# Feed-forward weight combinations S1 and S3 moved from GpSimd to VectorE in both feed-forward blocks

A Trainium2 kernel in raw Bass, reviewed for correctness before it was run.

## The reference

~~~python
import math
import jax, jax.numpy as jnp
from jax import lax
import numpy as np
D_MODEL = 1024
BATCH = 1
SEQ = 512
DEPTH = 1
DEC_BATCH = 1
DEC_SEQ = 64
PAST_LEN = 512
CHUNK = 64
N_META = 16
QBLOCK = 128
EPS = 1e-6
D_SSM = 2 * D_MODEL
SSM_HEAD_DIM = 64
SSM_HEADS = D_SSM // SSM_HEAD_DIM
SSM_GROUPS = 8
SSM_HPG = SSM_HEADS // SSM_GROUPS
D_STATE = 128
CONV_W = 4
D_CONV = D_SSM + 2 * SSM_GROUPS * D_STATE
ATTN_HEADS = 16
ATTN_HEAD_DIM = 64
D_ATTN = ATTN_HEADS * ATTN_HEAD_DIM
D_FF = 2816
OFF_XBC = D_SSM
OFF_DT = OFF_XBC + D_CONV
OFF_Q = OFF_DT + SSM_HEADS
OFF_K = OFF_Q + D_ATTN
OFF_V = OFF_K + D_ATTN
OFF_F = OFF_V + D_ATTN
OFF_GS = OFF_F + ATTN_HEADS
OFF_GA = OFF_GS + D_MODEL
D_IN_PROJ = OFF_GA + D_MODEL
kernel_name = 'fox_ssd_gated_hybrid_stream'
def rmsnorm(x, g):
    xf = x.astype(jnp.float32)
    y = xf * lax.rsqrt(jnp.mean(xf * xf, axis=-1, keepdims=True) + EPS)
    return (y * g.astype(jnp.float32)).astype(x.dtype)
def swiglu(x, w_in, w_out):
    a, b = jnp.split(x @ w_in, 2, axis=-1)
    return (jax.nn.silu(a) * b) @ w_out
def pad_time(a, front, back):
    cfg = [(0, 0)] * a.ndim
    cfg[1] = (front, back)
    return jnp.pad(a, cfg)
def causal_conv(xbc, hist, w, b):
    L = xbc.shape[1]
    xp = jnp.concatenate([hist.astype(xbc.dtype), xbc], axis=1)
    out = b + w[0] * xp[:, 0:L]
    for j in range(1, CONV_W):
        out = out + w[j] * xp[:, j:j + L]
    return jax.nn.silu(out), xp[:, -(CONV_W - 1):]
def ssd_chunked(x, dt, a, bmat, cmat, init):
    b, L = x.shape[:2]
    nc = L // CHUNK
    xd = (x * dt[..., None]).reshape(b, nc, CHUNK, SSM_GROUPS, SSM_HPG, SSM_HEAD_DIM)
    adt = (a * dt).reshape(b, nc, CHUNK, SSM_GROUPS, SSM_HPG)
    a_cs = jnp.cumsum(jnp.moveaxis(adt, 2, -1), axis=-1)
    bc = bmat.reshape(b, nc, CHUNK, SSM_GROUPS, D_STATE)
    cc = cmat.reshape(b, nc, CHUNK, SSM_GROUPS, D_STATE)
    seg = a_cs[..., :, None] - a_cs[..., None, :]
    causal = jnp.tril(jnp.ones((CHUNK, CHUNK), bool))
    ldec = jnp.exp(jnp.where(causal, seg, -jnp.inf))
    cb = jnp.einsum('bclgn,bcsgn->bcgls', cc, bc)
    y_diag = jnp.einsum('bcgls,bcgrls,bcsgrp->bclgrp', cb, ldec, xd)
    decay_st = jnp.exp(a_cs[..., -1:] - a_cs)
    st = jnp.einsum('bcsgn,bcgrs,bcsgrp->bcgrpn', bc, decay_st, xd)
    chunk_dec = jnp.exp(a_cs[..., -1])
    def step(carry, inp):
        s_c, d_c = inp
        return carry * d_c[..., None, None] + s_c, carry
    init_g = init.astype(jnp.float32).reshape(b, SSM_GROUPS, SSM_HPG, SSM_HEAD_DIM, D_STATE)
    final, prev = lax.scan(step, init_g, (jnp.moveaxis(st, 1, 0), jnp.moveaxis(chunk_dec, 1, 0)))
    prev = jnp.moveaxis(prev, 0, 1)
    y_off = jnp.einsum('bclgn,bcgrpn,bcgrl->bclgrp', cc, prev, jnp.exp(a_cs))
    y = (y_diag + y_off).reshape(b, L, SSM_HEADS, SSM_HEAD_DIM)
    return y, final.reshape(b, SSM_HEADS, SSM_HEAD_DIM, D_STATE)
def ssm_branch(z, xbc, dt_raw, conv_hist, ssm_init, front, back, lw):
    b, L = z.shape[:2]
    f32 = jnp.float32
    xbc, conv_state = causal_conv(xbc, conv_hist, lw['conv_w'], lw['conv_b'])
    xs, bm, cm = jnp.split(xbc, [D_SSM, D_SSM + SSM_GROUPS * D_STATE], axis=-1)
    xs = xs.reshape(b, L, SSM_HEADS, SSM_HEAD_DIM).astype(f32)
    bm = bm.reshape(b, L, SSM_GROUPS, D_STATE).astype(f32)
    cm = cm.reshape(b, L, SSM_GROUPS, D_STATE).astype(f32)
    dt = jax.nn.softplus(dt_raw.astype(f32) + lw['dt_bias'].astype(f32))
    a = -jnp.exp(lw['a_log'].astype(f32))
    y, final = ssd_chunked(pad_time(xs, front, back), pad_time(dt, front, back), a,
                           pad_time(bm, front, back), pad_time(cm, front, back), ssm_init)
    y = y[:, front:front + L] + lw['d_skip'].astype(f32)[:, None] * xs
    y = y.reshape(b, L, D_SSM) * jax.nn.silu(z.astype(f32))
    yg = y.reshape(b, L, SSM_GROUPS, D_SSM // SSM_GROUPS)
    yg = yg * lax.rsqrt(jnp.mean(yg * yg, axis=-1, keepdims=True) + EPS)
    y = yg.reshape(b, L, D_SSM) * lw['ssm_norm'].astype(f32)
    return y.astype(z.dtype), conv_state, final.astype(z.dtype)
def fox_attend(q, k, v, cq, ck, q_pos, k_pos):
    b, Lq = q.shape[:2]
    nb = -(-Lq // QBLOCK)
    pad = nb * QBLOCK - Lq
    qb = jnp.moveaxis(pad_time(q, 0, pad).reshape(b, nb, QBLOCK, ATTN_HEADS, ATTN_HEAD_DIM), 1, 0)
    cqb = jnp.moveaxis(pad_time(cq, 0, pad).reshape(b, nb, QBLOCK, ATTN_HEADS), 1, 0)
    pb = jnp.pad(q_pos, (0, pad), mode='edge').reshape(nb, QBLOCK)
    ckh = jnp.moveaxis(ck, 1, 2)
    scale = ATTN_HEAD_DIM ** -0.5
    def block(args):
        qi, cqi, pi = args
        s = jnp.einsum('bqhd,bkhd->bhqk', qi, k, preferred_element_type=jnp.float32) * scale
        s = s + jnp.moveaxis(cqi, 1, 2)[..., None] - ckh[:, :, None, :]
        s = jnp.where(k_pos[None, :] <= pi[:, None], s, -jnp.inf)
        p = jax.nn.softmax(s, axis=-1)
        return jnp.einsum('bhqk,bkhd->bqhd', p.astype(v.dtype), v)
    out = lax.map(block, (qb, cqb, pb))
    return jnp.moveaxis(out, 0, 1).reshape(b, nb * QBLOCK, ATTN_HEADS, ATTN_HEAD_DIM)[:, :Lq]
def pre_mix(h, lw):
    h = h + 0.5 * swiglu(rmsnorm(h, lw['norm_ffn1']), lw['ffn1_w_in'], lw['ffn1_w_out'])
    return h, rmsnorm(h, lw['norm_mix'])
def split_kvf(p, f_bias):
    b, L = p.shape[:2]
    k, v, f = jnp.split(p, [D_ATTN, 2 * D_ATTN], axis=-1)
    logf = jax.nn.log_sigmoid(f.astype(jnp.float32) + f_bias.astype(jnp.float32))
    return (k.reshape(b, L, ATTN_HEADS, ATTN_HEAD_DIM), v.reshape(b, L, ATTN_HEADS, ATTN_HEAD_DIM), logf)
def empty_history(b, dtype):
    return (jnp.zeros((b, CONV_W - 1, D_CONV), dtype),
            jnp.zeros((b, SSM_HEADS, SSM_HEAD_DIM, D_STATE), jnp.float32),
            jnp.zeros((b, 0, ATTN_HEADS, ATTN_HEAD_DIM), dtype),
            jnp.zeros((b, 0, ATTN_HEADS, ATTN_HEAD_DIM), dtype),
            jnp.zeros((b, 0, ATTN_HEADS), jnp.float32))
def layer(h, lw, conv_hist, ssm_init, k_pre, v_pre, logf_pre, front, back):
    b, L = h.shape[:2]
    h, u = pre_mix(h, lw)
    proj = u @ lw['w_in']
    z, xbc, dt_raw, q, kvf, g_ssm, g_attn = jnp.split(proj, [OFF_XBC, OFF_DT, OFF_Q, OFF_K, OFF_GS, OFF_GA], axis=-1)
    k, v, logf = split_kvf(kvf, lw['f_bias'])
    q = q.reshape(b, L, ATTN_HEADS, ATTN_HEAD_DIM)
    o_ssm, conv_state, ssm_state = ssm_branch(z, xbc, dt_raw, conv_hist, ssm_init, front, back, lw)
    P = k_pre.shape[1]
    k_all = jnp.concatenate([k_pre.astype(k.dtype), k], axis=1)
    v_all = jnp.concatenate([v_pre.astype(v.dtype), v], axis=1)
    c_all = jnp.cumsum(jnp.concatenate([logf_pre.astype(jnp.float32), logf], axis=1), axis=1)
    o_attn = fox_attend(q, k_all, v_all, c_all[:, P:], c_all, P + jnp.arange(L), jnp.arange(P + L))
    merged = (jax.nn.sigmoid(g_ssm) * (o_ssm @ lw['w_br_ssm'])
              + jax.nn.sigmoid(g_attn) * (o_attn.reshape(b, L, D_ATTN) @ lw['w_br_attn']))
    h = h + merged @ lw['w_out']
    h = h + 0.5 * swiglu(rmsnorm(h, lw['norm_ffn2']), lw['ffn2_w_in'], lw['ffn2_w_out'])
    return h, k, v, logf, ssm_state, conv_state
def setup_inputs(seed: int = 0) -> dict:
    key = jax.random.key(seed)
    ks = jax.random.split(key, 27)
    f32 = jnp.float32
    def nrm(k, shape, scale=1.0):
        return jax.random.normal(k, shape, f32) * scale
    def gain(k, shape):
        return 1.0 + 0.02 * jax.random.normal(k, shape, f32)
    dt0 = jnp.exp(jax.random.uniform(ks[15], (DEPTH, SSM_HEADS), f32, math.log(1e-3), math.log(1e-1)))
    return {
        'x_prompt': nrm(ks[0], (BATCH, SEQ, D_MODEL)),
        'x_sample': nrm(ks[1], (DEC_BATCH, DEC_SEQ, D_MODEL)),
        'cache_k': nrm(ks[2], (DEPTH, DEC_BATCH, PAST_LEN, ATTN_HEADS, ATTN_HEAD_DIM)),
        'cache_v': nrm(ks[3], (DEPTH, DEC_BATCH, PAST_LEN, ATTN_HEADS, ATTN_HEAD_DIM)),
        'cache_logf': jax.nn.log_sigmoid(2.0 + nrm(ks[4], (DEPTH, DEC_BATCH, PAST_LEN, ATTN_HEADS))),
        'state_ssm': nrm(ks[5], (DEPTH, DEC_BATCH, SSM_HEADS, SSM_HEAD_DIM, D_STATE), 0.5),
        'state_conv': nrm(ks[6], (DEPTH, DEC_BATCH, CONV_W - 1, D_CONV)),
        'meta_tokens': nrm(ks[7], (N_META, D_MODEL)),
        'norm_ffn1': gain(ks[8], (DEPTH, D_MODEL)),
        'ffn1_w_in': nrm(ks[9], (DEPTH, D_MODEL, 2 * D_FF), D_MODEL ** -0.5),
        'ffn1_w_out': nrm(ks[10], (DEPTH, D_FF, D_MODEL), D_FF ** -0.5),
        'norm_mix': gain(ks[11], (DEPTH, D_MODEL)),
        'w_in': nrm(ks[12], (DEPTH, D_MODEL, D_IN_PROJ), D_MODEL ** -0.5),
        'conv_w': nrm(ks[13], (DEPTH, CONV_W, D_CONV), CONV_W ** -0.5),
        'conv_b': nrm(ks[14], (DEPTH, D_CONV), 0.02),
        'dt_bias': dt0 + jnp.log(-jnp.expm1(-dt0)),
        'a_log': jnp.log(jax.random.uniform(ks[16], (DEPTH, SSM_HEADS), f32, 1.0, 16.0)),
        'd_skip': gain(ks[17], (DEPTH, SSM_HEADS)),
        'f_bias': jax.random.uniform(ks[18], (DEPTH, ATTN_HEADS), f32, 0.5, 3.0),
        'ssm_norm': gain(ks[19], (DEPTH, D_SSM)),
        'w_br_ssm': nrm(ks[20], (DEPTH, D_SSM, D_MODEL), D_SSM ** -0.5),
        'w_br_attn': nrm(ks[21], (DEPTH, D_ATTN, D_MODEL), D_ATTN ** -0.5),
        'w_out': nrm(ks[22], (DEPTH, D_MODEL, D_MODEL), D_MODEL ** -0.5),
        'norm_ffn2': gain(ks[23], (DEPTH, D_MODEL)),
        'ffn2_w_in': nrm(ks[24], (DEPTH, D_MODEL, 2 * D_FF), D_MODEL ** -0.5),
        'ffn2_w_out': nrm(ks[25], (DEPTH, D_FF, D_MODEL), D_FF ** -0.5),
        'norm_final': gain(ks[26], (D_MODEL,)),
    }
def reference(x_prompt, x_sample, cache_k, cache_v, cache_logf, state_ssm, state_conv, meta_tokens,
              norm_ffn1, ffn1_w_in, ffn1_w_out, norm_mix, w_in, conv_w, conv_b, dt_bias, a_log, d_skip,
              f_bias, ssm_norm, w_br_ssm, w_br_attn, w_out, norm_ffn2, ffn2_w_in, ffn2_w_out, norm_final):
    bp = x_prompt.shape[0]
    bs = x_sample.shape[0]
    hp = jnp.concatenate([jnp.broadcast_to(meta_tokens[None].astype(x_prompt.dtype), (bp, N_META, D_MODEL)), x_prompt], axis=1)
    hs = x_sample
    meta_h = meta_tokens[None]
    st_p = []
    st_s = []
    for l in range(DEPTH):
        lw = {'norm_ffn1': norm_ffn1[l], 'ffn1_w_in': ffn1_w_in[l], 'ffn1_w_out': ffn1_w_out[l],
              'norm_mix': norm_mix[l], 'w_in': w_in[l], 'conv_w': conv_w[l], 'conv_b': conv_b[l],
              'dt_bias': dt_bias[l], 'a_log': a_log[l], 'd_skip': d_skip[l], 'f_bias': f_bias[l],
              'ssm_norm': ssm_norm[l], 'w_br_ssm': w_br_ssm[l], 'w_br_attn': w_br_attn[l], 'w_out': w_out[l],
              'norm_ffn2': norm_ffn2[l], 'ffn2_w_in': ffn2_w_in[l], 'ffn2_w_out': ffn2_w_out[l]}
        hp, kp, vp, lfp, sp, cp = layer(hp, lw, *empty_history(bp, hp.dtype), (-hp.shape[1]) % CHUNK, 0)
        st_p.append((kp, vp, lfp, sp, cp))
        _, u_m = pre_mix(meta_h, lw)
        k_m, v_m, lf_m = split_kvf(u_m @ lw['w_in'][:, OFF_K:OFF_GS], lw['f_bias'])
        k_pre = jnp.concatenate([jnp.broadcast_to(k_m, (bs,) + k_m.shape[1:]).astype(cache_k.dtype), cache_k[l]], axis=1)
        v_pre = jnp.concatenate([jnp.broadcast_to(v_m, (bs,) + v_m.shape[1:]).astype(cache_v.dtype), cache_v[l]], axis=1)
        lf_pre = jnp.concatenate([jnp.broadcast_to(lf_m, (bs,) + lf_m.shape[1:]), cache_logf[l].astype(jnp.float32)], axis=1)
        hs, ks_, vs_, lfs, ss, cs = layer(hs, lw, state_conv[l], state_ssm[l], k_pre, v_pre, lf_pre, 0, (-hs.shape[1]) % CHUNK)
        st_s.append((ks_, vs_, lfs, ss, cs))
        if l + 1 < DEPTH:
            meta_h = layer(meta_h, lw, *empty_history(1, meta_h.dtype), (-N_META) % CHUNK, 0)[0]
    y_prompt = rmsnorm(hp[:, N_META:], norm_final)
    y_sample = rmsnorm(hs, norm_final)
    k_prompt = jnp.stack([s[0] for s in st_p])
    v_prompt = jnp.stack([s[1] for s in st_p])
    logf_prompt = jnp.stack([s[2] for s in st_p])
    ssm_prompt = jnp.stack([s[3] for s in st_p])
    conv_prompt = jnp.stack([s[4] for s in st_p])
    k_sample = jnp.stack([s[0] for s in st_s])
    v_sample = jnp.stack([s[1] for s in st_s])
    logf_sample = jnp.stack([s[2] for s in st_s])
    ssm_sample = jnp.stack([s[3] for s in st_s])
    conv_sample = jnp.stack([s[4] for s in st_s])
    return (y_prompt, y_sample, k_prompt, v_prompt, logf_prompt, ssm_prompt, conv_prompt,
            k_sample, v_sample, logf_sample, ssm_sample, conv_sample)
_drawn_inputs = setup_inputs
def setup_inputs(seed=0):
    import zlib
    import numpy as np
    out = dict(_drawn_inputs(seed))
    spreads = {}
    factors = {'cache_logf': 42.04,
     'norm_ffn1': 4.837,
     'd_skip': 200.0,
     'ssm_norm': 33.457,
     'norm_ffn2': 21.722,
     'norm_final': 21.925,
     'cache_k': 8.0,
     'cache_v': 6.876}
    for name, (base, spread) in spreads.items():
        noise = np.random.default_rng([zlib.crc32(name.encode()), seed]).standard_normal(out[name].shape)
        drawn = base * np.exp(spread * noise) if base else spread * noise
        out[name] = __import__('jax').numpy.asarray(drawn.astype(out[name].dtype))
    for name, factor in factors.items():
        out[name] = (out[name] * factor).astype(out[name].dtype)
    return out
~~~

## The kernel before

This version passed the check below.

Parts that the change does not touch are left out, as marked.

~~~python
from contextlib import ExitStack, contextmanager
import concourse.bass as bass
from concourse import mybir
F32 = mybir.dt.float32
F32R = mybir.dt.float32r
BF16 = mybir.dt.bfloat16
ALU = mybir.AluOpType
ACT = mybir.ActivationFunctionType
AX = mybir.AxisListType
P = 128
D = 1024
SAMPLE = 64
META = 16
SEQ = 512
PROMPT = META + SEQ
TOK = SAMPLE + PROMPT
PAST = 512
KT = D // P
FF = 2816
HEADS = 16
HD = 64
SSM_HEADS = 32
GROUPS = 8
NSTATE = 128
D_SSM = 2048
D_CONV = 4096
OFF_XBC = D_SSM
OFF_DT = OFF_XBC + D_CONV
OFF_Q = OFF_DT + SSM_HEADS
OFF_K = OFF_Q + D
OFF_V = OFF_K + D
OFF_F = OFF_V + D
OFF_GS = OFF_F + HEADS
OFF_GA = OFF_GS + D
EPS = 1e-6
NEG = -1e30
LEAST = 3e38
SCALE = float(HD) ** -0.5
TILES = 5
ROWS = [128, 128, 128, 128, TOK - 512]
HALF = TOK // 2
BANK = 512
PC_CONVW, PC_CONVB, PC_NORM, PC_SSMN, PC_STATE, PC_END = 0, 128, 160, 192, 208, 304
NORM_FFN1, NORM_MIX, NORM_FFN2, NORM_FINAL = range(4)
CS_ = 3
CP_ = CS_ + SAMPLE + 3
CW = CP_ + PROMPT
CO = CW - 3
CHUNKS = [(0, 64), (64, 128), (128, 256), (256, 384), (384, 512), (512, TOK)]
PARTS = [(0, 6), (6, 6), (12, 6), (18, 4)]
PLAIN_IN = (2, 1)
FF_TILES = FF // P
KEPT = [(0, SAMPLE), (SAMPLE + META, TOK)]
DENSE = TOK - META
DENSE_ROWS = [128, 128, 128, 128, DENSE - 512]
# ... lines 56 to 75 left out
class Duo:
    def __init__(self, ffn, q, into, part, n, fast, d, i, c):
        self.ffn, self.q, self.into, self.part, self.n, self.fast = ffn, q, into, part, n, fast
        self.d, self.i, self.c = d, i, c
# ... lines 80 to 83 left out
        self.at = (2048 if first else 0) if into else (2560 if n % 2 else 0)
def duos_of(ffn):
    d, i, c, out = (FF_TILES - PLAIN_IN[0]) * ffn, FF_TILES * ffn, 0, []
    for part, (_, nt) in enumerate(PARTS):
# ... lines 88 to 93 left out
FFN_DUOS = [duos_of(0), duos_of(1)]
UNITS = [2 * sum(not duo.fast for duo in duos) for duos in FFN_DUOS]
ADDED = 8 * len(PARTS)
PRODUCTS = ((0, "B11", 3, True), (1, "B21", 0, True), (2, "T1", 1, True), (3, "T2", 3, False),
# ... lines 98 to 107 left out
PRIMED = 2
MID = ["z", "x", "bc", "z", "x", "bc", "v", "q0", "q1", "k"]
DUOS = len(MID)
GATE_DUOS = 8
MID += ["gate"] * GATE_DUOS
MID_SLOT = [1, 0] * (len(MID) // 2)
OUTS = {"z": TILES, "v": TILES, "x": 2, "bc": 2, "q0": 1, "q1": 1, "k": 2, "gate": 2}
MID_OUTS = sum(OUTS[k] for k in MID[:DUOS])
GATE_OUTS = 2 * GATE_DUOS
OUT_AT = [sum(OUTS[k] for k in MID[:n]) for n in range(len(MID))]
MID_PER = [10, 5, 5, MID_OUTS, MID_OUTS, 0]
JOBS = 4 * TILES
STAGES = JOBS + 2
# ... lines 121 to 127 left out
QUARTERS = {1: [(0, 0), (0, 2), (0, 3), (0, 5)], 2: [(0, 2), (0, 5), (1, 0), (1, 2)], TILES: [(0, 2), (1, 2), (2, 2), (3, 2)]}
# ... lines 129 to 140 left out
SPREAD = (8, 13, 19, None, None, None)
NEXT = (None, None, None, 1, 3, 7)
# ... lines 143 to 212 left out
OPENING = {(0, 0): ((14, ("rsrow",)),),
# ... lines 214 to 220 left out
FIRST_STEPS = first_pieces(0, lambda n, t: OPENING.get((n, t), ()))
SSD_STEPS = ssd_window([3, 4, 5], 0) + ssd_window([6, 7, 8, 9], 1)
LOOP_STEPS = SSD_STEPS + heads_window()
LAST_STEPS = SSD_STEPS + gates_window()
BY_DVE, BY_ACT = (0, 1, 2, 4, 6), (3, 5, 7)
# ... lines 226 to 246 left out
def fox_ssd_hybrid_kernel(nc, x_prompt, x_sample, cache_k, cache_v, cache_logf, state_ssm, state_conv,
# ... lines 248 to 253 left out
    with ctx:
        def sb(name, shape, dt=F32, scope=ctx):
            return scope.enter_context(nc.sbuf_tensor(name, shape, dt))
        def sem(name):
            return ctx.enter_context(nc.semaphore(name))
# ... lines 259 to 262 left out
        h_spill = nc.dram_tensor("h_spill", [P, KT * TOK], F32).ap()
        oa_spill = nc.dram_tensor("oa_spill", [KT, P, TOK], F32).ap()
        os_spill = nc.dram_tensor("os_spill", [2 * KT, P, TOK], F32).ap()
        acs_rows = nc.dram_tensor("acs_rows", [SSM_HEADS, TOK], F32).ap()
        bias0_rows = nc.dram_tensor("bias0_rows", [HEADS, 2, PAST + P], F32).ap()
        biasp_rows = nc.dram_tensor("biasp_rows", [HEADS, PROMPT], F32).ap()
# ... lines 269 to 285 left out
        ps = ctx.enter_context(nc.psum_tensor("ps", [P, 8 * BANK], F32))
# ... lines 287 to 410 left out
        def apart(slot):
            return raw[:, slot, :, :].rearrange("p (k e) c -> p e k c", e=2)
        def chunk(slot, n, k):
            return apart(slot)[:, k - 1, :, (n - 1) * P:n * P]
        def column(slot, n):
# ... lines 416 to 477 left out
        X_MIX = 3 * KT
        base_added = (0, ADDED + 4 * KT)
        before_ffn = (KT, KT + UNITS[0] + 1 + 4 * MID_OUTS + GATE_OUTS + 4 * KT)
        def raw_loads(duo, slots):
            slot = slots[duo.s]
            return 32 * (USES[duo.ffn][slot] + duo.q // 2 + 1)
# ... lines 484 to 502 left out
        def space(w, duo):
            return as_row(w)[:, duo.at:duo.at + 256 * duo.nt]
        def whole(duo, slots):
            return raw[:, slots[duo.s], 0:duo.nt, :].rearrange("p k c -> p (k c)")
        SPLITS_MIX = len(FFN_DUOS[0]) + 2
        USES = [(0, 0), (19 + 1 + 20 + 4 + 2 + 4 + 2, 19 + 20 + 4 + 2 + 4 + 2)]
        block = ctx.enter_context(nc.Block())
        @block.sync
        def _(sp):
            st = Stream()
            def load(slot, parts):
                sp.wait_ge(split_done, st.duo(PRIMED - 1))
                for dst, src in parts:
                    sp.dma_start(dst, src).then_inc(raw_ready[slot], 16)
                st.duo.up()
                st.uses[slot].up()
# ... lines 519 to 523 left out
            def pair(s, w, c, apart):
                load(s, [(r(s, 0, KT, 0, P), w[:, :, bass.ds(c, P)]),
                         (r(s, 0, KT, P, 256), w[:, :, bass.ds(c + apart, P)])])
            def ffn(e, win, wout, slots):
                for duo in FFN_DUOS[e]:
                    t0, nt = PARTS[duo.part]
# ... lines 530 to 653 left out
            for w in (wbs[:, 0:KT], wbs[:, KT:2 * KT], wo):
                with looped(sp, 2, st.all(), [2, 1, 1, 0, 0, 0]) as i:
                    for n, s in enumerate((1, 0)):
                        wide(s, w, i * 512 + n * 256)
            ffn(1, win2, wout2, (1, 0))
            for f in range(2, KT + 1, 2):
                c = slice((f - 2) * P, f * P)
                sp.wait_ge(fin_ready, len([k for k in BY_DVE if k < f]))
                if f > 2:
                    sp.wait_ge(finb_ready, len([k for k in BY_ACT if k < f]))
                sp.dma_start(y_prompt[0, 64:448, c].rearrange("(t p) c -> p t c", p=P), ytok[:, 1:4, c]).then_inc(y_out, 16)
                sp.dma_start(y_sample[0, :, c], ytok[0:64, 0, c]).then_inc(y_out, 16)
                sp.dma_start(y_prompt[0, 0:64, c], ytok[64:128, 0, c]).then_inc(y_out, 16)
                sp.dma_start(y_prompt[0, 448:512, c], ytok[0:64, 4, c]).then_inc(y_out, 16)
            sp.wait_ge(y_out, 256)
        @block.gpsimd
        def _(pool):
            chain = Count()
            def link(ins):
                ins.then_inc(gch, 1)
                pool.wait_ge(gch, chain.up())
            def settle():
                pool.sem_inc(passed, 1)
            pool.sem_inc(z_used, PRIMED)
            def input_first(e, G, k):
                half = G["half"]
                gk = (G["act"], G["full"])[k // 2][:, k % 2, :]
                pool.wait_ge(gk_ready, 4 * e + k + 1)
                pool.tensor_tensor(G["xtlf"][:, k, 0, :], halfway(gk, 2, half), halfway(gk, 1, half), ALU.subtract).then_inc(xt_first, 1)
            def ffn(e, G, slots):
                duos = FFN_DUOS[e]
                pool.wait_ge(ss_ready, (1, 3)[e])
                for duo in duos:
                    if not duo.fast:
                        continue
                    slot = slots[duo.s]
                    before = duos[duo.q - 2] if duo.q > 1 else None
                    pool.wait_ge(raw_ready[slot], raw_loads(duo, slots))
                    pool.wait_ge(wl_part, 2 * duo.d)
                    pool.tensor_tensor(G["sums"][:, 0, :].rearrange("p (k c) -> p k c", k=4), chunk(slot, 2, 1), chunk(slot, 2, 2), ALU.add)\
                        .then_inc(s1_made, 1)
                    pool.wait_ge(s2_made, duo.d + 1)
                    pool.tensor_tensor(chunk(slot, 2, 1), chunk(slot, 1, 1), chunk(slot, 2, 1), ALU.subtract).then_inc(s3_made, 1)
            def input_half(n):
                c = slice(n * D // 2, (n + 1) * D // 2)
                for dst, src in ((xin[0:64, 0, c], x_sample[0, :, c]), (xin[64:80, 0, c], meta_tokens[:, c]),
                                 (xin[80:128, 0, c], x_prompt[0, 0:48, c]),
                                 (xin[:, 1:4, c], x_prompt[0, 48:432, c].rearrange("(t p) c -> p t c", p=P)),
                                 (xin[0:80, 4, c], x_prompt[0, 432:512, c])):
                    pool.dma_start(dst, src).then_inc(x_in[n], 16)
            input_half(0)
            link(pool.memset(ident[:, :], 0.0))
            link(pool.affine_select(out=ident[:, :], in_=ident[:, :], compare_op=ALU.not_equal, fill=1.0,
                                    base=0, pattern=[[-1, P]], channel_multiplier=1))
            input_half(1)
            pool.tensor_copy(identb[:, :], ident[:, :])
            pool.memset(epsb[:, :], EPS)
            pool.memset(ones[:, :], 1.0).then_inc(consts, 1)
            link(pool.memset(negmask[:, :, :], 0.0))
            link(pool.affine_select(out=negmask[:, :, :], in_=negmask[:, :, :], compare_op=ALU.is_ge,
                                    fill=-NEG, base=0, pattern=[[0, 2], [-1, P]], channel_multiplier=1))
            link(pool.memset(negmask[0:64, 0, 64:80], 0.0))
            link(pool.memset(mask01[:, :, :], 1.0))
            link(pool.affine_select(out=mask01[:, :, :], in_=mask01[:, :, :], compare_op=ALU.is_ge,
                                    fill=0.0, base=0, pattern=[[0, 2], [1, P]], channel_multiplier=-1))
            link(pool.memset(mask01[0:64, 0, 64:128], 0.0))
            link(pool.memset(scanm[:, :], 1.0))
            for c0, _ in CHUNKS:
                pool.memset(scanm[0:32, c0:c0 + 1], 0.0)
            pool.memset(scanm[32:48, 64:65], 0.0).then_inc(consts, 1)
            pool.wait_ge(par_ready, 1)
            for k in range(4):
                input_first(0, F1, k)
            ffn(0, F1, (0, 1))
            pool.wait_ge(dve_free, PRIMED + ADDED)
            pool.dma_start(h_spill, F1["h"][:, :, :].rearrange("p k t -> p (k t)")).then_inc(h_out, 16)
            for dst, src in ((clf[:, :, :], cache_logf[0, 0].rearrange("(a p) h -> p a h", p=P)),
                             (tcol[0:32, 0:1], dt_bias.rearrange("o h -> h o")),
                             (tcol[32:48, 0:1], f_bias.rearrange("o h -> h o")),
                             (tcol[0:32, 1:2], a_log.rearrange("o h -> h o"))):
                pool.dma_start(dst, src).then_inc(t_in, 16)
            pool.memset(tcol[0:32, 2:3], 1.0)
            link(pool.memset(tcol[32:48, 2:3], -1.0))
            pool.memset(tcol[:, 3:4], -1.0)
            pool.memset(nb0[:, 1, 0:PAST + SAMPLE], -NEG)
            pool.memset(nb0[:, 0, PAST + SAMPLE + META:], -NEG).then_inc(t_pool, 1)
            nsplit, hparts = Count(SPLITS_MIX), Count()
            def split_quarter(slot, c, cols, other):
                if c < 3:
                    hparts.up()
                else:
                    nsplit.up()
                if other:
                    return
                if c < 3:
                    pool.wait_ge(hi_part, hparts())
                else:
                    pool.wait_ge(hi_ready, nsplit())
                k = slice(2 * c, 2 * c + 2)
                ins = pool.tensor_tensor(wl[:, slot, k, 0:cols], raw[:, slot, k, 0:cols], wh[:, slot, k, 0:cols].bitcast(F32),
                                         ALU.subtract)
                if c == 3:
                    ins.then_inc(split_done, 1)
            def mid(now, steps):
                for step in flat(steps):
# ... lines 759 to 761 left out
                    if kind == "lin" and MID[g] == "z":
# ... lines 763 to 767 left out
                        settle()
                        link(pool.tensor_scalar(zt[0:m, b, :], zt[0:m, b, :], 1.0, None, ALU.add))
                        pool.tensor_tensor(zs[0:m, g, t, :], zt[0:m, b, :], zr[0:m, b, :], ALU.mult).then_inc(z_used, 1)
                    elif kind == "lin" and MID[g] == "x" and step[2] == 0:
# ... lines 772 to 797 left out
                    elif kind == "stage":
# ... lines 799 to 802 left out
                        for c0, c1 in KEPT:
                            pool.dma_start(G2["h"][:, k0:k1, to:to + c1 - c0], oa_spill[k0:k1, :, c0:c1].rearrange("j p t -> p j t"))\
                                .then_inc(stage_in[g], 16)
                            to += c1 - c0
            pool.wait_ge(dsk_in, 16)
            mid(0, FIRST_STEPS)
            pool.wait_ge(h_out, 16)
            pool.wait_ge(x_ready, X_MIX)
            link(pool.memset(qz[:, :, :], 0.0))
            for i in range(3):
                mid(i, LOOP_STEPS)
            mid(3, LAST_STEPS)
            n = X_MIX + KT
            for src, t0 in ((os_spill, 0), (os_spill, KT)):
                with looped(pool, 4, [], []) as i:
                    for b in range(2):
                        pool.wait_ge(x_ready, i * 2 + (n + b - 1))
                        settle()
                        to = 0
                        for c0, c1 in KEPT:
                            pool.dma_start(G2["full"][:, b, to:to + c1 - c0],
                                           src[bass.ds(i * 2 + (t0 + b), 1), :, c0:c1].rearrange("o p t -> p (o t)"))\
                                .then_inc(stage_in[b], 16)
                            to += c1 - c0
                n += KT
            for k in range(KT):
                pool.wait_ge(x_ready, n + k + 1)
                to = 0
                for c0, c1 in KEPT:
                    pool.dma_start(G2["h"][:, k, to:to + c1 - c0], h_spill[:, k * TOK + c0:k * TOK + c1]).then_inc(h_back[k // 2], 16)
                    to += c1 - c0
            for k in range(4):
                input_first(1, G2, k)
            ffn(1, G2, (1, 0))
        @block.scalar
        def _(act):
            st = Stream()
            chain, full, roots, scaled = Count(), Count(), Count(), Count()
            half = HALF
            for s in (seg_ready, sq_done, dec_ready, cst_ready, xb_ready, yT_ready, sto_ready, oT_ready):
                act.sem_inc(s, PRIMED)
            def link(ins):
                ins.then_inc(ach, 1)
                act.wait_ge(ach, chain.up())
            def split(slot, free_at, cols=256, nk=KT, to=None):
                act.wait_ge(raw_ready[slot], split_uses(slot))
                act.wait_ge(*free_at) if isinstance(free_at, tuple) else act.wait_ge(lin_out, free_at)
                to = slot if to is None else to
                act.activation(wh[:, to, 0:nk, 0:cols], raw[:, slot, 0:nk, 0:cols], ACT.Copy).then_inc(hi_ready, 1)
            def split_quarter(slot, c, free_at, cols):
                if c == 0:
                    act.wait_ge(raw_ready[slot], split_uses(slot))
                    act.wait_ge(lin_out, free_at)
                k = slice(2 * c, 2 * c + 2)
                act.activation(wh[:, slot, k, 0:cols], raw[:, slot, k, 0:cols], ACT.Copy).then_inc(hi_ready if c == 3 else hi_part, 1)
            def split_uses(slot):
                st.uses[slot].up()
                u = st.uses[slot]
                return u.n * 32 if u.i is None or u.per == 0 else u.i * (32 * u.per) + u.n * 32
            def square(m, to=None):
                if m >= 3:
# ... lines 864 to 885 left out
            def scale_back(f):
# ... lines 887 to 891 left out
                ins.then_inc(finb_ready, 1)
            def ffn(e, slots, b):
                last = e == 1
                half, duos = G["half"], FFN_DUOS[e]
                actb, full, hh = G["act"], G["full"], G["hh"]
                def upper_x(duo):
                    act.wait_ge(raw_ready[slots[duo.s]], raw_loads(duo, slots))
                    act.wait_ge(*place_free(duo, duos, 1))
                    act.activation(two_places(wh, 0), column(slots[duo.s], 1), ACT.Copy).then_inc(wh_part, 1)
                def upper_y(duo):
                    act.wait_ge(s4_made, duo.d + 1)
                    act.wait_ge(*place_free(duo, duos, 4))
                    act.activation(places(wh, 2, 3), G["sums"][:, :, :].rearrange("p s c -> p (s c)"), ACT.Copy).then_inc(wh_part, 1)
                def upper_z(duo):
                    act.wait_ge(s3_made, duo.d + 1)
                    act.wait_ge(*place_free(duo, duos, 6))
                    act.activation(two_places(wh, 5), column(slots[duo.s], 2), ACT.Copy).then_inc(hi_ready, 1)
                def upper_plain(duo):
                    act.wait_ge(raw_ready[slots[duo.s]], raw_loads(duo, slots))
                    act.wait_ge(*space_free(duo, duos))
                    act.activation(space(wh, duo), whole(duo, slots), ACT.Copy).then_inc(hi_ready, 1)
                def snap(duo, which):
                    n, before = duo.s, duos[duo.q - 2] if duo.q > 1 else None
                    act.wait_ge(prod_done, 7 * duo.d + (1, 3, 4, 6)[which])
                    if which == 0:
                        if not duos[duo.q - 1].into:
                            act.wait_ge(dve_free, added_by(duos[duo.q - 1], 1))
                        elif before is None:
                            act.wait_ge(xt_made, 4 * e + 4)
                        elif before.into:
                            act.wait_ge(hid_made, before.i + 1)
                    elif which == 1 and before is not None and before.into:
                        act.wait_ge(hid_ready, before.i + 1)
                    dst = (halfway(actb[:, n, :], 1, half), halfway(full[:, n, :], 2, half),
                           halfway(actb[:, n, :], 2, half), halfway(full[:, n, :], 1, half))[which]
# ... lines 927 to 997 left out
            G = F1
# ... lines 999 to 1009 left out
            act.wait_ge(consts, 1)
            act.wait_ge(raw_ready[0], 32)
            st.uses[0].up()
            act.activation(wh[:, 0], raw[:, 0], ACT.Copy).then_inc(hi_ready, 1)
# ... lines 1014 to 1055 left out
            def mid(now, steps):
                for step in flat(steps):
# ... lines 1058 to 1101 left out
                    elif kind == "rsrow":
                        act.wait_ge(rsb_T, 1)
                        act.activation(F1["rs"][:, :], bank(4, TOK), ACT.Copy).then_inc(rsb_ready, 1)
                    elif kind == "norm" and g < KT:
                        act.wait_ge(sc_ready, g + 1)
# ... lines 1107 to 1207 left out
                    elif kind == "oa":
                        if g == 0:
                            act.wait_ge(stage_in[0], 32)
                            act.wait_ge(stage_in[1], 32)
                        act.activation(G2["xbh"][:, g, :], G2["h"][:, g, :], ACT.Copy).then_inc(xhi_ready, 1)
            mid(0, FIRST_STEPS)
            for i in range(3):
# ... lines 1215 to 1239 left out
            for n, s in enumerate((1, 0, 1, 0)):
                split(1 - s, st.out())
                st.duo.up()
                for u in range(2):
# ... lines 1244 to 1249 left out
                    if m % 2 == 0:
                        input_tile(1, m // 2, G["h"][:, m, :])
                        if m > 1:
                            input_upper(1, m // 2 - 1)
            ffn(1, (1, 0), 4)
            gain(4)
            gain(5)
# ... lines 1257 to 1265 left out
        def _(dve):
# ... lines 1267 to 1274 left out
            def split(slot, cols=256, nk=KT, to=None):
                to = slot if to is None else to
                dve.wait_ge(hi_ready, nsplit.up())
                dve.tensor_tensor(wl[:, to, 0:nk, 0:cols], raw[:, slot, 0:nk, 0:cols], wh[:, to, 0:nk, 0:cols].bitcast(F32), ALU.subtract)\
                    .then_inc(split_done, 1)
            def x_lower(dst, k, src, hi):
                dve.wait_ge(xhi_ready, xhi.up())
                dve.tensor_tensor(dst[:, bass.ds(k, 1), 0:2 * half], src, hi[:, bass.ds(k, 1), 0:2 * half].bitcast(F32), ALU.subtract)\
                    .then_inc(x_ready, 1)
            def lower_g(dst, hi, m, which):
                dve.wait_ge(xhi_ready, xhi.up())
                dve.scalar_tensor_tensor(out=dst[:, m, 0:2 * half], in0=G["h"][:, m, :],
                                         scalar=par[:, PC_NORM + KT * which + m:PC_NORM + KT * which + m + 1],
                                         in1=hi[:, m, 0:2 * half].bitcast(F32), op0=ALU.mult, op1=ALU.subtract).then_inc(x_ready, 1)
            def gather(m, of=None):
                dve.wait_ge(sq_ready, squares.up())
                if m == 0:
                    return
                if m > 1:
                    dve.wait_ge(sq_used, roots.n * (KT - 1) + m - 1)
                ins = dve.tensor_tensor(G["ss"][:, :], G["ss"][:, :], (G["sq"] if of is None else of)[:, m % 2, :], ALU.add)
                ins.then_inc(sq_used, 1)
                if m == KT - 1:
                    dve.wait_ge(sq_used, roots.n * (KT - 1) + m)
                    dve.sem_inc(ss_ready, 1)
            def inverse():
                dve.wait_ge(root_ready, roots.up())
                dve.reciprocal(G["rs"][:, :], G["rs"][:, :]).then_inc(rs_ready, 1)
                dve.wait_ge(rs_ready, roots())
            def add_to_h(m, b):
                dve.wait_ge(lin_out, st.out.up())
                hm = in_halves(G["h"][:, bass.ds(m, 1), :].rearrange("p o t -> p (o t)"))
                dve.scalar_tensor_tensor(out=hm, in0=halves(b, half=half), scalar=0.5, in1=hm, op0=ALU.mult, op1=ALU.add)\
                    .then_inc(dve_free, 1)
                st.dve.up()
            def input_sums(e, k):
                half, which, m = G["half"], (NORM_FFN1, NORM_FFN2)[e], 2 * k + 1
                g = par[:, PC_NORM + KT * which + m:PC_NORM + KT * which + m + 1]
                gk = (G["act"], G["full"])[k // 2][:, k % 2, :]
                t = [G["xtlf"][:, k, n, :] for n in range(4)]
                dve.wait_ge(xt_first, 4 * e + k + 1)
                for n, (out, of, less) in enumerate(((t[1], 2, t[0]), (t[2], 2, halfway(gk, 2, half)), (t[3], 1, t[1]))):
                    ins = dve.scalar_tensor_tensor(out=out, in0=halfway(G["h"][:, m, :], of, half), scalar=g, in1=less,
                                                   op0=ALU.mult, op1=ALU.subtract)
                    if n == 1:
                        link(ins)
                ins.then_inc(xt_made, 1)
            def input_lower(e, k):
                dve.wait_ge(xt_hi, 4 * e + k + 1)
                dve.tensor_tensor(G["xtl"][:, k, :, :], G["xtlf"][:, k, :, :], G["xth"][:, k, :, :].bitcast(F32), ALU.subtract).then_inc(xt_ready, 1)
            def ffn(e, slots):
                last = e == 1
                half, duos = G["half"], FFN_DUOS[e]
                actb, full, hh, hl, sums = G["act"], G["full"], G["hh"], G["hl"], G["sums"]
                rs = in_halves(G["rs"][:, :])
                def sum_2(duo):
                    dve.wait_ge(s1_made, duo.d + 1)
                    dve.tensor_tensor(sums[:, 1, :].rearrange("p (k c) -> p k c", k=4), sums[:, 0, :].rearrange("p (k c) -> p k c", k=4),
                                      chunk(slots[duo.s], 1, 1), ALU.subtract).then_inc(s2_made, 1)
                def sum_4(duo):
                    dve.wait_ge(s2_made, duo.d + 1)
                    dve.tensor_tensor(sums[:, 2, :].rearrange("p (k c) -> p k c", k=4), chunk(slots[duo.s], 1, 2),
                                      sums[:, 1, :].rearrange("p (k c) -> p k c", k=4), ALU.subtract).then_inc(s4_made, 1)
                def lower_x(duo):
                    dve.wait_ge(wh_part, 2 * duo.d + 1)
                    dve.tensor_tensor(two_places(wl, 0), column(slots[duo.s], 1), two_places(wh, 0).bitcast(F32), ALU.subtract).then_inc(wl_part, 1)
                def lower_y(duo):
                    dve.wait_ge(wh_part, 2 * duo.d + 2)
                    dve.tensor_tensor(places(wl, 2, 3), sums[:, :, :].rearrange("p s c -> p (s c)"), places(wh, 2, 3).bitcast(F32),
                                      ALU.subtract).then_inc(wl_part, 1)
                def lower_z(duo):
                    dve.wait_ge(hi_ready, nsplit.up())
                    dve.tensor_tensor(two_places(wl, 5), column(slots[duo.s], 2), two_places(wh, 5).bitcast(F32), ALU.subtract).then_inc(split_done, 1)
                def lower_plain(duo):
                    dve.wait_ge(hi_ready, nsplit.up())
                    dve.tensor_tensor(space(wl, duo), whole(duo, slots), space(wh, duo).bitcast(F32), ALU.subtract).then_inc(split_done, 1)
                def gate_a(duo):
                    a = in_halves(actb[:, duo.s, :])
                    if duo.fast:
                        dve.wait_ge(snap_ready, 4 * duo.d + 3)
                        dve.wait_ge(prod_done, 7 * duo.d + 5)
                        link(dve.tensor_tensor(a, halves(duo.b, half=half), a, ALU.add))
                        dve.tensor_tensor(a, a, rs, ALU.mult).then_inc(a_ready, 1)
                    else:
                        dve.wait_ge(lin_out, unit_out(duo, 0))
                        dve.tensor_tensor(a, halves(duo.b, half=half), rs, ALU.mult).then_inc(a_ready, 1)
                def gate_b(duo):
                    a, b = in_halves(actb[:, duo.s, :]), in_halves(full[:, duo.s, :])
                    if duo.fast:
                        dve.wait_ge(snap_ready, 4 * duo.d + 4)
                        dve.wait_ge(prod_done, 7 * duo.d + 7)
                        dve.tensor_tensor(b, halves(duo.b + 2, half=half), b, ALU.add).then_inc(c_done, 1)
                        dve.wait_ge(c_done, duo.d + 1)
                        dve.wait_ge(gated, duo.i + 1)
# ... lines 1369 to 1373 left out
                def hidden_lower(duo):
                    dve.wait_ge(hid_hi, duo.i + 1)
                    dve.tensor_tensor(hl[:, duo.n, :], full[:, duo.s, :], hh[:, duo.n, :].bitcast(F32), ALU.subtract).then_inc(hid_ready, 1)
                def add_out(duo, u):
                    hm, scaled = G["h"][:, 2 * duo.n + u, :], actb[:, u, :]
                    dve.wait_ge(lin_out, unit_out(duo, u))
                    link(dve.tensor_tensor(in_halves(scaled), halves(duo.b + 2 * u, half=half), rs, ALU.mult))
                    dve.scalar_tensor_tensor(out=hm, in0=scaled, scalar=0.5, in1=hm, op0=ALU.mult, op1=ALU.add).then_inc(dve_free, 1)
                    st.dve.up()
                if not last:
                    lower_plain(duos[1])
                    input_lower(0, 2)
# ... lines 1386 to 1391 left out
                for duo in duos:
                    q, prev = duo.q, duos[duo.q - 1] if duo.q else None
                    after = duos[q + 1] if q + 1 < len(duos) else None
                    if duo.fast:
                        if prev.into:
                            gate_b(prev)
                        lower_z(duo)
                        if after.fast:
                            sum_2(after)
                        if prev.into:
                            hidden_lower(prev)
                        if after.fast:
                            lower_x(after)
                            sum_4(after)
                        else:
                            lower_plain(after)
                        gate_a(duo)
                        if after.fast:
                            lower_y(after)
                    elif duo.into:
                        if q == 0:
                            inverse()
                        else:
                            gate_b(prev)
                        if after.fast:
                            sum_2(after)
                            sum_4(after)
# ... lines 1419 to 1453 left out
            G = F1
# ... lines 1455 to 1475 left out
            def stage(i, n):
# ... lines 1477 to 1484 left out
                if n < JOBS:
# ... lines 1486 to 1495 left out
                    dve.tensor_tensor_reduce(out=scores(t), in0=bank(4, w, m, at=BANK - before), in1=bs, scale=1.0, scalar=LEAST,
                                             op0=ALU.add, op1=ALU.min, accum_out=mx[0:m, n % 4:n % 4 + 1]).then_inc(s_free, 1)
            def mid(now, steps):
                for step in flat(steps):
# ... lines 1500 to 1502 left out
                    elif kind == "norm":
                        if g < KT:
                            dve.wait_ge(rsb_ready, 1)
                            if g >= 2:
                                dve.wait_ge(x_ready, X_MIX - KT + g - 1)
                            dve.tensor_tensor(F1["full"][:, g % 2, :], F1["h"][:, g, :], F1["rs"][:, :], ALU.mult).then_inc(sc_ready, 1)
                        if g:
                            k = g - 1
                            dve.wait_ge(xhi_ready, xhi.up())
                            dve.scalar_tensor_tensor(out=xal[:, k, :], in0=F1["full"][:, k % 2, :],
                                                     scalar=par[:, PC_NORM + KT * NORM_MIX + k:PC_NORM + KT * NORM_MIX + k + 1],
                                                     in1=xah[:, k, :].bitcast(F32), op0=ALU.mult, op1=ALU.subtract).then_inc(x_ready, 1)
                    elif kind == "t1":
                        dve.wait_ge(act_free, KT + 1)
# ... lines 1517 to 1592 left out
                    elif kind == "s2":
# ... lines 1594 to 1617 left out
                        dve.wait_ge(xd_ready, i * 10 + (tau + 1))
                        dve.tensor_tensor(y2[0:m, :], bank(6, 256, m, at=256), xsk[0:m, tau % 2, :], ALU.add).then_inc(y_used, 1)
                        dve.wait_ge(y_used, i * 10 + (PRIMED + tau + 1))
                        link(dve.tensor_tensor(y1[0:m, :], y1[0:m, :], y2[0:m, :], ALU.add))
# ... lines 1622 to 1651 left out
            G = G2
# ... lines 1653 to 1707 left out
        def _(pe):
# ... lines 1709 to 1741 left out
            def sum_squares(b):
                pe.wait_ge(ss_ready, roots.up())
                for a in range(4):
                    ins = pe.matmul(bank(b + a, half // 2, at=half), ones[:, :], G["ss"][:, a * half // 2:(a + 1) * half // 2],
                                    start=True, stop=True)
                ins.then_inc(ss_summed, 1)
            def ffn(e, G, sums, opening=lambda at: None, closing=None):
                half, duos = G["half"], FFN_DUOS[e]
                xh, xl, hh, hl = G["xh"], G["xl"], G["hh"], G["hl"]
# ... lines 1751 to 1755 left out
                def banks_free(duo):
# ... lines 1757 to 1759 left out
                    elif not before.into:
                        pe.wait_ge(dve_free, added_by(before, 1))
                    elif before.fast:
                        pe.wait_ge(c_done, before.d + 1)
                    else:
                        pe.wait_ge(hid_made, before.i + 1)
                    if duo.q == q_at + 1 and duo.b == b:
                        pe.wait_ge(root_ready, roots())
                def fast(duo):
                    banks_free(duo)
                    for p, name, b, start in PRODUCTS:
                        if p in (0, 2):
                            pe.wait_ge(wl_part, 2 * duo.d + (1 if p == 0 else 2))
                        if p == 5:
                            duo_split()
# ... lines 1775 to 1808 left out
            G = F1
# ... lines 1810 to 1835 left out
            def token_sums(at):
                if at == 17:
                    pe.wait_ge(ss_ready, roots.up())
                    for t in range(TILES):
                        m = ROWS[t]
# ... lines 1841 to 2068 left out
            last_turn(3)
            pe.wait_ge(ss_ready, roots.up())
            for t in range(TILES):
                m = DENSE_ROWS[t]
# ... lines 2073 to 2076 left out
_INS = ["x_prompt", "x_sample", "cache_k", "cache_v", "cache_logf", "state_ssm", "state_conv", "meta_tokens",
        "norm_ffn1", "ffn1_w_in", "ffn1_w_out", "norm_mix", "w_in", "conv_w", "conv_b", "dt_bias", "a_log", "d_skip",
        "f_bias", "ssm_norm", "w_br_ssm", "w_br_attn", "w_out", "norm_ffn2", "ffn2_w_in", "ffn2_w_out", "norm_final"]
_OUTS = [(1, SEQ, D), (1, SAMPLE, D), (1, 1, PROMPT, HEADS, HD), (1, 1, PROMPT, HEADS, HD), (1, 1, PROMPT, HEADS),
         (1, 1, SSM_HEADS, HD, NSTATE), (1, 1, 3, D_CONV), (1, 1, SAMPLE, HEADS, HD), (1, 1, SAMPLE, HEADS, HD),
         (1, 1, SAMPLE, HEADS), (1, 1, SSM_HEADS, HD, NSTATE), (1, 1, 3, D_CONV)]
def kernel(**inputs):
# ... lines 2084 to 2089 left out
    for name in _INS:
        a = _np.ascontiguousarray(inputs[name])
        arrays[f"in_{name}_dram"] = a
        args.append(nc.dram_tensor(f"in_{name}_dram", a.shape, _mybir.dt.from_np(a.dtype), kind="ExternalInput").ap())
    for i, shape in enumerate(_OUTS):
        args.append(nc.dram_tensor(f"out_{i}_dram", shape, _mybir.dt.float32, kind="ExternalOutput").ap())
# ... lines 2096 to 2099 left out
~~~

## The change

Each fast feed-forward duo needs four combinations of weight chunks. Until now GpSimd made S1 and S3 while VectorE made S2 and S4, with a semaphore exchange per duo. This version makes all four on VectorE inside `sum_2` and `sum_4`, removing the cross-engine round trips and the contention over the SBUF port that GpSimd shares with VectorE. S3 is issued between S1 and S2, so it fills the wait for S1 and releases ScalarE's `upper_z` earlier.

~~~diff
--- before.py
+++ after.py
@@ -679,22 +679,8 @@
                 half = G["half"]
                 gk = (G["act"], G["full"])[k // 2][:, k % 2, :]
                 pool.wait_ge(gk_ready, 4 * e + k + 1)
                 pool.tensor_tensor(G["xtlf"][:, k, 0, :], halfway(gk, 2, half), halfway(gk, 1, half), ALU.subtract).then_inc(xt_first, 1)
-            def ffn(e, G, slots):
-                duos = FFN_DUOS[e]
-                pool.wait_ge(ss_ready, (1, 3)[e])
-                for duo in duos:
-                    if not duo.fast:
-                        continue
-                    slot = slots[duo.s]
-                    before = duos[duo.q - 2] if duo.q > 1 else None
-                    pool.wait_ge(raw_ready[slot], raw_loads(duo, slots))
-                    pool.wait_ge(wl_part, 2 * duo.d)
-                    pool.tensor_tensor(G["sums"][:, 0, :].rearrange("p (k c) -> p k c", k=4), chunk(slot, 2, 1), chunk(slot, 2, 2), ALU.add)\
-                        .then_inc(s1_made, 1)
-                    pool.wait_ge(s2_made, duo.d + 1)
-                    pool.tensor_tensor(chunk(slot, 2, 1), chunk(slot, 1, 1), chunk(slot, 2, 1), ALU.subtract).then_inc(s3_made, 1)
             def input_half(n):
                 c = slice(n * D // 2, (n + 1) * D // 2)
                 for dst, src in ((xin[0:64, 0, c], x_sample[0, :, c]), (xin[64:80, 0, c], meta_tokens[:, c]),
                                  (xin[80:128, 0, c], x_prompt[0, 0:48, c]),
@@ -723,9 +709,8 @@
             pool.memset(scanm[32:48, 64:65], 0.0).then_inc(consts, 1)
             pool.wait_ge(par_ready, 1)
             for k in range(4):
                 input_first(0, F1, k)
-            ffn(0, F1, (0, 1))
             pool.wait_ge(dve_free, PRIMED + ADDED)
             pool.dma_start(h_spill, F1["h"][:, :, :].rearrange("p k t -> p (k t)")).then_inc(h_out, 16)
             for dst, src in ((clf[:, :, :], cache_logf[0, 0].rearrange("(a p) h -> p a h", p=P)),
                              (tcol[0:32, 0:1], dt_bias.rearrange("o h -> h o")),
@@ -832,9 +817,8 @@
                     pool.dma_start(G2["h"][:, k, to:to + c1 - c0], h_spill[:, k * TOK + c0:k * TOK + c1]).then_inc(h_back[k // 2], 16)
                     to += c1 - c0
             for k in range(4):
                 input_first(1, G2, k)
-            ffn(1, G2, (1, 0))
         @block.scalar
         def _(act):
             st = Stream()
             chain, full, roots, scaled = Count(), Count(), Count(), Count()
@@ -1327,8 +1311,13 @@
                 half, duos = G["half"], FFN_DUOS[e]
                 actb, full, hh, hl, sums = G["act"], G["full"], G["hh"], G["hl"], G["sums"]
                 rs = in_halves(G["rs"][:, :])
                 def sum_2(duo):
+                    dve.wait_ge(raw_ready[slots[duo.s]], raw_loads(duo, slots))
+                    dve.tensor_tensor(sums[:, 0, :].rearrange("p (k c) -> p k c", k=4), chunk(slots[duo.s], 2, 1), chunk(slots[duo.s], 2, 2),
+                                      ALU.add).then_inc(s1_made, 1)
+                    dve.tensor_tensor(chunk(slots[duo.s], 2, 1), chunk(slots[duo.s], 1, 1), chunk(slots[duo.s], 2, 1), ALU.subtract)\
+                        .then_inc(s3_made, 1)
                     dve.wait_ge(s1_made, duo.d + 1)
                     dve.tensor_tensor(sums[:, 1, :].rearrange("p (k c) -> p k c", k=4), sums[:, 0, :].rearrange("p (k c) -> p k c", k=4),
                                       chunk(slots[duo.s], 1, 1), ALU.subtract).then_inc(s2_made, 1)
                 def sum_4(duo):
~~~

## The check

The check is the build for the chip, then a run in the instruction-level simulator with its race detector on. The run must end, and the outputs must be finite and agree with the reference within bounds. The ways it can end:

A. it passes
B. a data race: two accesses to the same memory (SBUF, PSUM or DRAM) that nothing orders, a PSUM bank conflict among them
C. a semaphore race: a wait that different increments can meet, or an increment or clear that is not ordered with a wait and can change what the wait sees
D. deadlock or hang: instructions wait on each other for ever, whether the build finds the cycle, the simulator stops, or the run times out
E. NaN or inf turns up in an output or on the way
F. wrong values: finite, but they differ from the reference by more than the check allows
G. a read of memory that was never written or still holds another tile's data, or an access out of bounds
H. the build refuses the kernel: no space, an operand or instruction that the hardware rules do not allow, or a check of the builder such as low-precision accumulation
I. the chip stops the program with an error

## The review, before the run

**Counts.** `s1_made`, `s2_made` and `s3_made` each rise once per `sum_2` call, and `sum_2` must already run once per fast duo in order, because `s2_made` was counted that way. `dve.wait_ge(s1_made, duo.d + 1)` is now a self-wait that is met. ScalarE's `act.wait_ge(s3_made, duo.d + 1)` in `upper_z` still sees one increment per duo. No count is off.

**Load against read.** `dve.wait_ge(raw_ready[slots[duo.s]], raw_loads(duo, slots))` is the expression GpSimd and ScalarE used, worth 32 per load. SP refills a slot only after `split_done`. `lower_z` raises that after `hi_ready`, which ScalarE raises after `s3_made`. The reload cannot overtake S1 or S3, and no later load can meet this wait. Safe.

**Deadlock.** VectorE already blocked here on `s1_made`, which needed the same load plus `wl_part`. It now needs less. GpSimd goes directly to `pool.wait_ge(dve_free, PRIMED + ADDED)`, which is 34 and is reached only when block 0 has added all its output. The spill of `h` and the writes to `tcol` and `nb0` stay behind that wait. The dropped `ss_ready` wait is covered because VectorE runs its own `gather` first.

**Values.** S3 = chunk(1,1) − chunk(2,1) is written in place. Only S1 needs the old chunk(2,1): S2 reads chunk(1,1), S4 reads chunk(1,2), and `upper_x` reads column 1. Executed in program order, the numbers are unchanged. Shapes and fp32 operands match the existing S2.

**RAW on `sums`.** S2 waits for `s1_made` and S4 for `s2_made`. `lower_y` waits for `wh_part`, which follows `s4_made`. Safe.

**WAR on the raw chunk: the least trusted place.** S1 reads `chunk(slots[duo.s], 2, 1)`. The next VectorE instruction writes those bytes and no wait stands between them. The old code had `pool.wait_ge(s2_made, duo.d + 1)` there. S2 never touches chunk(2,1), so the only data hazard that wait covered was S1's read. The new `s1_made` wait comes after S3 has been issued, too late to order the pair.

**WAR on `sums[:, 0]`.** `lower_y` of the previous fast duo reads all of `sums`, and the new S1 overwrites part of it. The old `pool.wait_ge(wl_part, 2 * duo.d)` ordered the two and is gone. After a fast into-duo, `gate_b(prev)` contains the self-wait `dve.wait_ge(c_done, duo.d + 1)` behind `lower_y`, so that path is still ordered. After an output duo `gate_b` is skipped. `lower_z` waits on `hi_ready`, which does not imply that `lower_y` finished. Whether anything orders that path depends on code left out.

**Does program order on VectorE suffice?** The Trainium skill's VectorE page says its per-instruction drain does not make same-engine read-after-write safe; it does not state the case for write-after-read. In practice a later instruction's writes should trail an earlier one's reads, so the silicon would probably be correct.

The kernel itself suggests a stricter rule. In `norm`, `dve.wait_ge(x_ready, X_MIX - KT + g - 1)` guards the rewrite of `F1["full"][:, g % 2, :]`. ScalarE's read is already covered by the earlier `xhi_ready` wait, so this wait orders only VectorE's own earlier read before VectorE's write. GpSimd likewise links its `scanm` memset before overwriting single columns. `input_sums` places just one link where one is enough, so waits are not scattered freely. No visible same-engine WAR in the old version lacks an ordering path.

If the detector demands completion before an overlapping write, the first `sum_2` of block 0 trips it. If it accepts in-order reads on one engine, everything else closes and the version passes.

Chances: A 0.37, B 0.55, C 0.02, D 0.02, E 0.005, F 0.015, G 0.005, H 0.01, I 0.005.
Forecast: B

## The result

The version failed with a data race.

~~~text
RaceCondition: Single-core race (core 0)
WRITE(sums1) without proper synchronization with prior op READ(sums1) which is DVE instruction #44, but this WRITE is only synchronized with DVE instructions through #41.
Prior Instruction I-5774 : DVE TensorTensor wait:S[wh_part]>=2 out=[dt.float32r@wl_set+1024:[[4096, 128], [1, 1536]]] in=[dt.float32@sums1_set:[[1536, 128], [1, 1536]], dt.float32@wh_set+1024:[[4096, 128], [1, 1536]]] op=AluOpType.subtract  update:S[wl_part]++1
Current Instruction I-5781 : DVE TensorTensor wait:S[raw_ready1]>=64 out=[dt.float32@sums1_set:[[1536, 128], [1, 512]]] in=[dt.float32@raw_set+2176:[[4096, 128], [512, 4], [1, 128]], dt.float32@raw_set+2432:[[4096, 128], [512, 4], [1, 128]]] op=AluOpType.add  update:S[s1_made]++1
~~~

## The repair

A later version passed the same check. Against the failing version:

~~~diff
--- before.py
+++ after.py
@@ -1307,18 +1307,19 @@
                 dve.wait_ge(xt_hi, 4 * e + k + 1)
                 dve.tensor_tensor(G["xtl"][:, k, :, :], G["xtlf"][:, k, :, :], G["xth"][:, k, :, :].bitcast(F32), ALU.subtract).then_inc(xt_ready, 1)
             def ffn(e, slots):
                 last = e == 1
                 half, duos = G["half"], FFN_DUOS[e]
                 actb, full, hh, hl, sums = G["act"], G["full"], G["hh"], G["hl"], G["sums"]
                 rs = in_halves(G["rs"][:, :])
                 def sum_2(duo):
                     dve.wait_ge(raw_ready[slots[duo.s]], raw_loads(duo, slots))
+                    dve.wait_ge(wl_part, 2 * duo.d)
                     dve.tensor_tensor(sums[:, 0, :].rearrange("p (k c) -> p k c", k=4), chunk(slots[duo.s], 2, 1), chunk(slots[duo.s], 2, 2),
                                       ALU.add).then_inc(s1_made, 1)
                     dve.tensor_tensor(chunk(slots[duo.s], 2, 1), chunk(slots[duo.s], 1, 1), chunk(slots[duo.s], 2, 1), ALU.subtract)\
                         .then_inc(s3_made, 1)
                     dve.wait_ge(s1_made, duo.d + 1)
                     dve.tensor_tensor(sums[:, 1, :].rearrange("p (k c) -> p k c", k=4), sums[:, 0, :].rearrange("p (k c) -> p k c", k=4),
                                       chunk(slots[duo.s], 1, 1), ALU.subtract).then_inc(s2_made, 1)
                 def sum_4(duo):
                     dve.wait_ge(s2_made, duo.d + 1)
~~~

## Why

The move dropped a wait. In the deleted GpSimd `ffn`, S1 stood behind `pool.wait_ge(wl_part, 2 * duo.d)`. The new `sum_2` on VectorE has only `dve.wait_ge(raw_ready[slots[duo.s]], raw_loads(duo, slots))` before the same add, and that orders the add behind the weight load, not behind the previous duo's `lower_y`.

The message can be placed by its numbers. The prior instruction waits `wh_part>=2`, and `lower_y` waits `2 * duo.d + 2`, so it is `lower_y` of duo d = 0. It reads all 1536 columns of `sums`. The current instruction waits `raw_ready1>=64`. In block 0 `USES` is 0, so 32 × (q // 2 + 1) = 64 gives q = 2 or 3. `PLAIN_IN` is `(2, 1)` and the code calls `lower_plain(duos[1])`, so duos 0 and 1 are plain, q = 2 is d = 0 and q = 3 is d = 1. The racing write is therefore S1 of d = 1, which rewrites the first 512 columns of `sums`.

It is issued in the trip for q = 2, whose order is `gate_b(prev)`, `lower_z(duo)`, `sum_2(after)`. Three things could have supplied the order.

- `gate_b(prev)` has a VectorE self-wait on `c_done`, but it sits under `if duo.fast:`, and here `prev` is duo 1, which is plain.
- `lower_z` waits on `hi_ready`. ScalarE raises that in `upper_z` after `s3_made`, and S3 is issued before `lower_y`. It says nothing about the end of `lower_y`.
- The `raw_ready` wait concerns the DMA.

So the write is known to follow VectorE only through #41, while `lower_y` is #44. VectorE's program order alone does not satisfy the detector for this pair.

The repair is the one added line, `dve.wait_ge(wl_part, 2 * duo.d)`. For d = 1 it asks for 2, and the two increments are those of `lower_x` and `lower_y` of d = 0. For d = 1 `lower_x(after)` comes after `sum_2(after)` in the loop, so at the wait only 2 increments have been issued and the last one, from `lower_y` of d = 0, is required. The increment is attached to the reading instruction itself, so this is a real completion order and not a way round the checker. It closes no cycle of its own, because every increment it needs comes from an instruction earlier in VectorE's own order. For d = 0 it waits for 0 and is met at once, which fits the first `sum_2` having gone through without a report.

The repair leaves the S1-to-S3 pair alone. S1 still reads `chunk(slots[duo.s], 2, 1)`, the next instruction still overwrites it with no wait between, and that version passed. The lost `s2_made` wait is thus not what the check objected to.

The evidence does not settle why that pair is accepted. Both instructions address the chunk by the same pattern, while `lower_y` and S1 address `sums` with different extents, but no run isolates this. Which instruction #41 is, is not printed. Only one pair is reported, so whether block 1 or the trips after an output duo would also have raced is not shown.

## On a chip

Probably only the checker objects: `gate_b(prev)` and `lower_z` lie between `lower_y` and S1 on VectorE, and S1 would have to overwrite `sums` while `lower_y` was still reading it, which would spoil the low parts of the weights. The Trainium skill's VectorE page describes a pipe drain after each operation but adds that a next operation that is not held starts earlier; it reports stale data only for read-after-write, and not with another VectorE operation in between; no measurement of a write after a read is shown, so this is inference.

## The review in hindsight

The letter was right, and the review named the true cause: S1 overwrites `sums[:, 0]`, which `lower_y` reads, and the `wl_part` wait "ordered the two and is gone". It then ranked that below the raw chunk and wrote that "the first `sum_2` of block 0 trips it". The report came at the second `sum_2`, on `sums`, and the S1-to-S3 pair stayed unguarded in the version that passed.

The step that went wrong was the list of predecessors: "After a fast into-duo" and "After an output duo". A plain into-duo was not considered. `PLAIN_IN`, `lower_plain(duos[1])` and the `if duo.fast:` above the `c_done` wait showed that the first fast duo of block 0 has a plain predecessor and skips that wait, although the rest of `gate_b` is left out.

The closing alternative, that the detector either trips on S1-to-S3 or "everything else closes", was assumed as well. The detector accepted that pair and rejected the other.

## What to carry to other kernels

When work moves from one engine to another, list every wait that stood before it and carry each over, or name the line that replaces it. A wait that looks like a cross-engine handshake may also guard a buffer's reuse, and after the move that reuse can lie within one engine. Program order on VectorE did not satisfy the race detector when `sums` was rewritten after an earlier read, although it raised no objection to S3 rewriting the chunk that S1 had read; for `sums`, a wait on the reading instruction's own increment did. Check the guard on every kind of predecessor a loop can have, including the first trips that take another branch.
